# A change to a kernel

A Trainium2 kernel in raw Bass. Each change is traced through the code before it is run; then its result is given, and at the end why.

## The inputs

From the reference program:

~~~python
D_MODEL = 1024
BATCH = 1
SEQ = 512
DEPTH = 1
GRID_W = 64
CTX_LEN = 256
NA_HEADS = 8
NA_HEAD_DIM = 64
NA_WIDTH = NA_HEADS * NA_HEAD_DIM
NA_KH = 8
NA_KW = 16
NA_QB_W = 16
NA_KB_W = NA_QB_W + NA_KW
NA_NCB = GRID_W // NA_QB_W
HG_HEADS = 4
HG_DK = 128
HG_WIDTH = HG_HEADS * HG_DK
HG_CHUNK = 64
MIX_WIDTH = NA_WIDTH + HG_WIDTH
IN_COLS = 3 * NA_WIDTH + 5 * HG_WIDTH
PEER_HEADS = 8
PEER_NKEYS = 128
PEER_EXPERTS = PEER_NKEYS * PEER_NKEYS
PEER_TOPK = 16
PEER_DQ = 256
PEER_BLOCK = 128
N_MOD = 6
EPS = 1e-6
DEPTH_2 = 2
N_MEM = 256
HEAD_DIM = 64
N_MEM_HEADS = 4
MEM_WIDTH = N_MEM_HEADS * HEAD_DIM
CONV_WIDTH = D_MODEL - MEM_WIDTH
CONV_K = 3
N_Q_HEADS = CONV_WIDTH // HEAD_DIM
N_KV_HEADS = 4
GROUP = N_Q_HEADS // N_KV_HEADS
Q_WIDTH = N_Q_HEADS * HEAD_DIM
KV_WIDTH = N_KV_HEADS * HEAD_DIM
A_PROJ = 3 * CONV_WIDTH + MEM_WIDTH
B_PROJ = Q_WIDTH + MEM_WIDTH
WINDOW = 128
BLOCK = 128
REL_BUCKETS = 32
REL_MAX_DIST = 128
N_A = DEPTH_2 // 2
N_B = DEPTH_2 - N_A
def setup_inputs(seed=0):
    out = dict(first_inputs(seed))
    for name, value in second_inputs(seed + 1).items():
        if name != "x":
            out[name + "_2"] = value
    return out
def setup_inputs(seed=0):
    import zlib
    import numpy as np
    out = dict(_drawn_inputs(seed))
    spreads = {}
    factors = {'b_mod': 3.397,
     'norm1': 3.205,
     'na_rpb': 8.0,
     'hg_lb': 3.259,
     'hg_norm': 4.134,
     'kv_norm_2': 6.553,
     'b_sinks_2': 8.0,
     'mem_norm_2': 8.0}
    for name, (base, spread) in spreads.items():
        noise = np.random.default_rng([zlib.crc32(name.encode()), seed]).standard_normal(out[name].shape)
        drawn = base * np.exp(spread * noise) if base else spread * noise
        out[name] = jnp.asarray(drawn.astype(out[name].dtype))
    for name, factor in factors.items():
        out[name] = (out[name] * factor).astype(out[name].dtype)
    return out
~~~

## The kernel

This version passes the check below. Parts that the changes do not touch are left out, as marked.

~~~python
from contextlib import ExitStack
import collections
import math
import numpy as np
import concourse.bass as bass
from concourse import mybir
from concourse.alu_op_type import AluOpType as ALU
ACT = mybir.ActivationFunctionType
AX = mybir.AxisListType
F32 = mybir.dt.float32
F32R = mybir.dt.float32r
U32 = mybir.dt.uint32
ds = bass.ds
P = 128
D, T, L, MEM = 1024, 512, 256, 256
KC = D // P
# ... lines 17 to 27 left out
PE_H, NKEYS, TOPK = 8, 128, 16
KV_H, GROUP, SWA_H = 4, 3, 12
# ... lines 30 to 42 left out
def bucket_starts():
# ... lines 44 to 47 left out
    bucket = np.where(dist < half, dist, np.minimum(far, BUCKETS - 1))
    return [int(np.argmax(bucket >= b)) if (bucket >= b).any() else MAXD for b in range(BUCKETS)] + [MAXD]
class Chain:
    def __init__(self, engine, sem):
        self.engine, self.sem, self.done, self.turn = engine, sem, 0, 0
    def __call__(self, ins):
        self.done = self.done + 1
        ins.then_inc(self.sem, 1)
        self.engine.wait_ge(self.sem, self.turn + self.done)
    def loop(self, i, per):
        self.before, self.per, self.turn, self.done = self.done, per, i * per + self.done, 0
    def end(self, turns):
        assert self.done == self.per, (self.done, self.per)
        self.done, self.turn = self.before + turns * self.per, 0
def program(nc, io, out):
    whole = ExitStack()
    where = {}
    def sb(name, shape, dt=F32, on=whole):
        tensor = on.enter_context(nc.sbuf_tensor(name, shape, dt))
        where[name] = nc.sbuf_base - 4 * math.prod(shape[1:])
        return tensor
    def sem(name):
        return whole.enter_context(nc.semaphore(name))
# ... lines 71 to 89 left out
    w_landed = [sem(f"w_landed{u}") for u in range(SLOTS)]
    mm_done = [sem(f"mm_done{u}") for u in range(SLOTS)]
# ... lines 92 to 94 left out
        sp.nop(nofuse=True)
# ... lines 96 to 106 left out
    hi_ready = [sem(f"hi_ready{u}") for u in range(SPLIT)]
    split_done = [sem(f"split_done{u}") for u in range(SPLIT)]
    rhs_hi_ready, rhs_ready = sem("rhs_hi_ready"), sem("rhs_ready")
# ... lines 110 to 113 left out
        sp.nop(nofuse=True)
# ... lines 115 to 123 left out
    def weights(w, c0, n=P):
        return w[ds(c0, P), :].rearrange("p (k n) -> p k n", n=n)
# ... lines 126 to 128 left out
    with front:
        MODW = 2 * P
        M_FIRST, M_ALL = 8, 6 * D // MODW
        w_hi = sb("fr_w_hi", [P, 3, KC, P], F32R, on=front)
        w_lo = sb("fr_w_lo", [P, 3, KC, P], F32R, on=front)
        x_hi = sb("fr_x_hi", [P, KC, T], F32R, on=front)
# ... lines 135 to 147 left out
        def load_qkv(sp, r):
            for u in range(3):
                load_split(sp, u, r, (wslot[:, u, :, :], weights(io["w_in"], r * P + u * NA_H * DH)))
# ... lines 151 to 153 left out
        first_q, first_z, first_vT = early[:, 0:T], early[:, T:T + T + L], early[:, T + T + L:T + 2 * (T + L)]
        with ExitStack() as local:
# ... lines 156 to 167 left out
            c_rows = sb("na_c_rows", [P, D], on=local)
            rstd_c = sb("na_rstd_c", [P, L], on=local)
            qT = wring[:, 3 * D:4 * D].rearrange("p (a t) -> p a t", a=2)
            kT = wring[:, 4 * D:4 * D + 2 * (T + L)].rearrange("p (a t) -> p a t", a=2)
# ... lines 172 to 176 left out
            def mod_tile(m):
                return (first_ring if m < M_FIRST else later_ring)[m % 4].rearrange("p (k n) -> p k n", n=MODW if m < M_FIRST else D)
            c_in, c_ready, mod_dotted = stage_sem("na_c_in"), stage_sem("na_c_ready"), stage_sem("na_mod_dotted")
            consts_in, x_in, mod_in = sem("consts_in"), [sem(f"x_in{n}") for n in range(3)], [sem(f"mod_in{u}") for u in range(4)]
            padded, silu_ready, x_squared, x_added, x_rooted = [stage_sem(f"na_{x}") for x in ("padded", "silu_ready", "x_squared", "x_added", "x_rooted")]
            mod_used, mod_evac, mod_summed, gained = sem("mod_used"), sem("mod_evac"), sem("mod_summed"), sem("mod_gained")
# ... lines 183 to 227 left out
            with nc.Block() as block:
                @block.sync
                def _(sp):
                    def load_mod(m):
# ... lines 232 to 237 left out
                        src = weights(io["w_mod"], m * P, MODW) if m < M_FIRST else io["w_mod_rows"][(m - M_FIRST) * MODW:(m - M_FIRST + 1) * MODW, :].rearrange("(j p) n -> p j n", p=P)
                        sp.dma_start(mod_tile(m), src).then_inc(mod_in[m % 4], 16)
                    def load_bias(r):
                        if r >= 2:
                            sp.wait_ge(logits, 2 * BLOCKS * (r - 1))
                        sp.dma_start(bias[:, r % 2, 0:ZERO, :], io["na_bias"][r * P:(r + 1) * P, :].rearrange("p (s n) -> p s n", s=ZERO)).then_inc(bias_in[r % 2], 16)
                    sp.dma_start(const[:, :], io["const_small"]).then_inc(consts_in, 16)
                    for half in range(2):
                        sp.dma_start(xT[:, 4 * half:4 * half + 4, :], io["x"][:, half * 4 * T:(half + 1) * 4 * T].rearrange("p (k t) -> p k t", t=T)).then_inc(x_in[half], 16)
                    sp.dma_start(ctxT, io["ctx"].rearrange("p (k t) -> p k t", t=L)).then_inc(x_in[2], 16)
                    sp.dma_start(c_rows[:, :], io["c_row"].broadcast_to([P, D])).then_inc(c_in, 16)
# ... lines 249 to 267 left out
                    for u, column in enumerate(HG_FIRST):
                        load_split(sp, u, PAIRS, (wslot[:, u, :, :], weights(io["w_in"], HG_COL0 + column * HG_WIDTH)))
                    for m in range(19, M_ALL):
                        load_mod(m)
                    for u, column in enumerate((2, 4)):
                        load_split(sp, u, PAIRS + 1, (wslot[:, u, :, :], weights(io["w_in"], HG_COL0 + column * HG_WIDTH)))
# ... lines 274 to 391 left out
                def _(act):
# ... lines 393 to 399 left out
                    def stage(r, j):
# ... lines 401 to 408 left out
                        elif j >= PIECES:
                            dst = {HQ: first_q, HF: first_z[:, 0:T], HFC: first_z[:, T:], HV: first_vT[:, 0:T], HVC: first_vT[:, T:]}[j]
# ... lines 411 to 454 left out
                    act.activation(rstd[:, :], ps[:, 4, :], ACT.Ln, scale=1.0 / D, bias=eps[:, 0:1]).then_inc(x_rooted, 1)
                    act.wait_ge(x_added, KC + 4)
                    act.activation(rstd_c[:, :], ps[:, 5, 0:L], ACT.Ln, scale=1.0 / D, bias=eps[:, 0:1]).then_inc(x_rooted, 1)
# ... lines 458 to 542 left out
                    link(last)
                    full(0)
                    for k in range(2 * KC):
                        if k + 1 < 2 * KC:
                            full(k + 1)
                        low(k)
                    split_lo(dve, parts, 0, 1)
                    split_lo(dve, parts, 1, 1)
                    for n in range(UNITS + 1):
                        if n < UNITS:
                            logit(n)
                        if n:
                            prob(n - 1)
                        split_at(n, lambda u, r: split_lo(dve, parts, u, r))
                        if n > UNITS - 2:
                            split_lo(dve, parts, n - (UNITS - 1), PAIRS + 1)
                        if n == 0:
                            dve.wait_ge(c_ready, 1)
                        if n < M_ALL - M_FIRST:
                            mod_dots(M_FIRST + n)
                    dve.wait_ge(mod_dotted, 2 * (M_ALL - M_FIRST))
                    late, bias_at = mod[:, 2 * M_FIRST:, 0], ROWS_A["b_mod"] + 2 * M_FIRST
                    link(dve.tensor_tensor(late, late, vA[:, bias_at:ROWS_A["b_mod"] + 6 * KC], ALU.add))
                    dve.scalar_tensor_tensor(gain2[:, :], mod[:, 4 * KC:5 * KC, 0], 1.0, vA[:, ROWS_A["norm2"]:ROWS_A["norm2"] + KC], ALU.add, ALU.mult)
            end_ring(3, PAIRS)
            rhs_chunks[0] += 2 * KC
            for u in range(3):
                his[u] += PAIRS
                splits[u] += PAIRS
        def over(holder, name, at, shape):
# ... lines 573 to 578 stand in the diff
        head_rest = sem("wo_head_rest")
        rest_done, rest_added, rest_squared, rest_total, rest_rooted = sem("wo_rest_done"), sem("wo_rest_added"), sem("wo_rest_squared"), sem("wo_rest_total"), sem("wo_rest_rooted")
        def first_sum(n, last=False):
            return ps[:, n // 2, n % 2 * P:(n % 2 + 1) * P] if last else ps[:, n // 4, n % 4 * P:(n % 4 + 1) * P]
        HEAD_BANK, HEAD_SUM = 6, 5
        def out_first(pe, n, chunks):
            for k in chunks:
                mm = pe.matmul(first_sum(n, k == KC - 1), out_w[n][:, k, :], yT[:, k, 0:P], start=k in (0, KC - 1), stop=k >= KC - 2)
            if k >= KC - 2:
                mm.then_inc(out_first_done, 1)
        def add_first(dve, n, last, to):
            dve.scalar_tensor_tensor(to, first_sum(n, last), mod[:, 2 * KC + n, 0:1], x_first[:, n, :], ALU.mult, ALU.add).then_inc(out_first_added, 1)
        def out_rest(pe, n, chunks):
            for k in chunks:
                mm = pe.matmul(ps[:, 4 + n % 4, 0:T - P], out_w[n][:, k, :], yT[:, k, P:], start=k == 0, stop=k == KC - 1)
            if k == KC - 1:
                mm.then_inc(rest_done, 1)
        with ExitStack() as local:
            DIAG = 32
            LAYERS = LEVELS - 1
            FINE = 2
            flat = lambda x: x.rearrange("p a n -> p (a n)")
            cut = flat(xT[:, :, :])[:, 0:LEVELS * T].rearrange("p (l t) -> p l t", t=T)
            next_q = flat(xT[:, :, :])[:, LEVELS * T:]
            z = flat(hT[:, :, :])[:, 0:2 * (T + L)].rearrange("p (d t) -> p d t", d=2)
            f = flat(hT[:, :, :])[:, 2 * (T + L):4 * (T + L)].rearrange("p (d t) -> p d t", d=2)
            kd0 = flat(hT[:, :, :])[:, 4 * (T + L):5 * (T + L)]
            block_ = flat(hT[:, :, :])[:, 5 * (T + L):5 * (T + L) + NCH * DIAG].rearrange("p (c t) -> p c t", t=DIAG)
            q_key = flat(memT[:, :, :])
            q = q_key[:, 0:T]
            key = q_key[:, T:].rearrange("p (d t) -> p d t", d=2)
            b = wring[:, 3 * D:3 * D + 2 * (T + L)].rearrange("p (d t) -> p d t", d=2)
            kdT = wring[:, 3 * D + 2 * (T + L):3 * D + 3 * (T + L)].rearrange("p (t n) -> p t n", n=P)
            vT = wring[:, 3 * D + 3 * (T + L):3 * D + 4 * (T + L)]
# ... lines 613 to 637 left out
            PIECES = 6
            COLUMN = {Q: 0, F0: 1, F1: 2, V: 3, G: 4}
            WEIGHT = {Q: 0, F0: 1, V: 2, F1: 3, G: 4}
            STEPS = 5 * HG_H
            assert tuple(COLUMN[j] for j in (Q, F0, V)) == HG_FIRST
            GROUPS = (range(0, 4), range(4, LEVELS))
            assert CH == P and NA_H * DH // P + HG_H == KC
            def place(n):
                return n % 3, n // 3
            def piece_bank(r, j):
                return 2 * (j % 2) if r == 0 else 0
            def halves(x, n, d):
                half = CH >> (n + 1)
                y = x.rearrange("p (b e j) -> p b e j", e=2, j=half)
                lo, hi = y[:, :, 0, :], y[:, :, 1, :]
                return (hi, lo, lo[:, :, half - 1:half]) if d == 0 else (lo, hi, hi[:, :, 0:1])
            def both(x, n, q_at, k_at):
                half = CH >> (n + 1)
                return bass.AP(x.tensor, x.offset + q_at, [list(x.ap[0]), [k_at - q_at, 2], [2 * half, T // (2 * half)], [1, half]])
            with nc.Block() as block:
                @block.sync
                def _(sp):
                    sp.dma_start(go[:, :, :].rearrange("p a t -> p (a t)"), io["const_go"]).then_inc(go_in, 16)
                    sp.dma_start(pairs[:, :, :].rearrange("p a t -> p (a t)"), io["const_pairs"]).then_inc(masks_in, 16)
                    for r in range(1, HG_H):
                        for j in (Q, F0, V, F1, G):
                            u, t = place(5 * r + WEIGHT[j])
                            load_split(sp, u, t, (wslot[:, u, :, :], weights(io["w_in"], r * DK + HG_COL0 + COLUMN[j] * HG_WIDTH)))
                    for part, u in enumerate((0, 1)):
                        sp.wait_ge(mm_done[u], turns[u] + (STEPS - 1 - u) // 3 + 1)
                        sp.nop(nofuse=True)
# ... lines 669 to 674 stand in the diff
                        sp.dma_start(wslot[:, side, :, :], weights(io["wq"], side * P)).then_inc(w_landed[side], 16)
                @block.tensor
                def _(pe):
                    def piece(r, j):
                        bank = piece_bank(r, j)
                        if r:
                            pe.wait_ge(staged, PIECES * r + j - (j == F0))
                        elif j == VT:
                            pe.wait_ge(staged, V + 1)
                        elif j >= 2:
                            pe.wait_ge(staged, j - 1)
                        if j == VT:
                            for t in range(TT + LT):
                                mm = pe.transpose(ps[:, bank + t // 4, t % 4 * P:(t % 4 + 1) * P], (vT if r else first_vT)[:, t * P:(t + 1) * P], ident[:, :])
                            mm.then_inc(turned_v, 1)
                            return
                        u, t = place(5 * r + WEIGHT[j])
                        pe.wait_ge(split_done[u], splits[u] + t + 1)
                        if r and j == F0:
                            three_pass(pe, ps[:, bank + 1, 0:L], u, c_hi, c_lo)
                            pe.wait_ge(staged, PIECES * r + j)
                        mm = three_pass(pe, ps[:, bank, :], u, x_hi, x_lo)
                        if j in (F1, V) or j == F0 and r == 0:
                            mm = three_pass(pe, ps[:, bank + 1, 0:L], u, c_hi, c_lo)
                        mm.then_inc(mm_done[u], 1)
                    def turn_keys(i, d):
                        pe.wait_ge(kd_ready, 2 * i + d + 1)
                        if i or d:
                            pe.wait_ge(kdT_ready, 2 * i + d)
                        if i and d == 0:
                            pe.wait_ge(head_done, i)
# ... lines 706 to 816 left out
                def _(act):
# ... lines 818 to 853 left out
                    def queries(i):
# ... lines 855 to 858 left out
                        act.activation(q, next_q if i else first_q, ACT.Silu).then_inc(gates, 1)
# ... lines 860 to 1113 left out
        with ExitStack() as local:
            sq_first = sb("wo_sq", [P, KC, P], on=local)
            with nc.Block() as block:
                @block.sync
                def _(sp):
                    sp.dma_start(xT[:, :, P:], io["x"].rearrange("p (k t) -> p k t", t=T)[:, :, P:]).then_inc(x_rest_in, 16)
                    sp.dma_start(memT[:, :, :], io["mem"].rearrange("p (k t) -> p k t", t=MEM)).then_inc(mem_in, 16)
# ... lines 1121 to 1137 left out
                def _(act):
# ... lines 1139 to 1146 left out
                    act.activation(rstd[:, 0:P], ps[:, 7, T - P:], ACT.Ln, scale=1.0 / D, bias=eps[:, 0:1]).then_inc(out_total, 1)
# ... lines 1148 to 1157 left out
    FIRST = 5
    ROUTES = list(range(FIRST, PE_H)) + list(range(FIRST))
    WQ_USES = 1 + PE_H // 2
    def load_wq(sp, pair, it, h):
        for side in range(2):
            u = 2 * pair + side
            load_weights(sp, u, it, (wslot[:, u, :, :], weights(io["wq"], (2 * h + side) * P)))
    n2_scaled, n2_out = sem("n2_scaled"), sem("n2_out")
    local = whole
    RING = 14
    HK = PE_H * TOPK
    GROUPS = 4
    PER = P // GROUPS
    ROUND = PER // 8
    ROUNDS, TOKENS = PER // ROUND, GROUPS * ROUND
    PITCH = PER - ROUND
    ring = sb("pe_ring", [P, RING, D], on=local)
    FIRST_RING, OUT_RING, OUT_FREE = 5, 10, 28
    htok = sb("pe_htok", [P, TT, D], on=local)
    assert where["pe_ring"] + 4 * OUT_RING * D == where["fr_x_lo"] and where["pe_htok"] == where["fr_c_hi"]
    spot = sb("pe_spot", [P, 2, GROUPS, (ROUND + 1) * PER - ROUND], on=local)
    idx = sb("pe_idx", [P, TT, HK], U32, on=local)
    idxf = sb("pe_idxf", [P, 2, HK], on=local)
    vidx = sb("pe_vidx", [P, 2, P], U32, on=local)
    g = sb("pe_g", [P, TT, HK], on=local)
    dots = sb("pe_dots", [P, 2, HK], on=local)
    wgt = sb("pe_wgt", [P, 2, HK], on=local)
    PAIR = 2
    soft = sb("pe_soft", [P, PAIR, TOPK], on=local)
    total = sb("pe_total", [P, PAIR], on=local)
    iota16 = sb("pe_iota16", [P, TOPK + 1], on=local)
    HT = T // 2
    work = sb("la_work", [P, 10 * HT], on=local)
    flat = lambda x: x.rearrange("p a n -> p (a n)")
# ... lines 1192 to 1198 stand in the diff
    def within(holder, name, at, shape, dt=F32):
        return nc.alloc_sbuf_tensor_at(name, shape, dt, offset=where[holder] + 4 * at)
    qT = within("la_w_hi", "pe_qT", 0, [P, 2, T])
    keysT = within("la_w_hi", "pe_keysT", 2 * T, [P, 2, 2, NKEYS])
    STAIR = 8
    CAND = TOPK + 7 * STAIR + 8
    cand = within("la_w_hi", "pe_cand", 3 * T, [P, PAIR, CAND])
    place_t, place_e, place_d = [within("la_w_hi", f"pe_place_{x}", 3 * T + PAIR * CAND + n * PAIR * TOPK, [P, PAIR, TOPK]) for n, x in enumerate("ted")]
    match = within("la_w_hi", "pe_match", 4 * T, [P, 2, PAIR * TOPK, TOPK])
    top, itopf, placef = [within("la_w_hi", f"pe_{x}", 6 * T + n * 64, [P, 2, PAIR, TOPK]) for n, x in enumerate(("top", "itopf", "placef"))]
    itop, place = [within("la_w_hi", f"pe_{x}", 6 * T + n * 64, [P, 2, PAIR, TOPK], U32) for n, x in ((3, "itop"), (4, "place"))]
    picked = within("la_w_hi", "pe_picked", 6 * T + 5 * 64, [P, 2, PAIR * TOPK])
    best, pos = within("la_w_hi", "pe_best", 6 * T + 6 * 64, [P, PAIR, TOPK]), within("la_w_hi", "pe_pos", 6 * T + 6 * 64 + 32, [P, PAIR, TOPK], U32)
    h_hi, h_lo, b_hi, b_lo = [within(holder, f"la_{x}", at, [P, KC, HT], F32R) for holder, x, at in
                              (("hT", "h_hi", 0), ("hT", "h_lo", KC * HT), ("yT", "b_hi", 0), ("yT", "b_lo", KC * HT))]
    w_raw, w_lo = within("wring", "la_w_raw", 0, [P, RAW, KC, P]), within("wring", "la_w_lo", 0, [P, RAW, KC, P], F32R)
    q_near, q_far = wring[:, 5 * D:6 * D].rearrange("p (i n) -> p i n", n=HT), htok[:, 1, :].rearrange("p (i n) -> p i n", n=HT)
    kT = sb("la_k", [P, KV_H // 2, T], on=local)
    v = sb("la_v", [P, KV_H // 2, TT, P], on=local)
    area = lambda at, n: work[:, at * HT:(at + n) * HT].rearrange("p (i n) -> p i n", n=HT)
    spare = lambda at, n: flat(ring)[:, at * HT:(at + n) * HT].rearrange("p (i n) -> p i n", n=HT)
    s_atts = [x.rearrange("p (u b) n -> p u b n", b=2) for x in (area(0, 6), spare(12, 6))]
    pTs = [x.rearrange("p (u b) n -> p u (b n)", b=2) for x in (area(6, 4), spare(18, 4))]
    v_raws = [area(4, 2), spare(22, 2)]
    biases = [within("hT", "sw_bias", 0, [P, SWA_H, 2 * P]), spare(0, SWA_H)]
    u_cv, made_cv, taps_cv, y_cv, out_cv = area(0, 2), area(2, 1), area(3, 2), area(5, 1), area(6, 2)
    gated = sb("la_gated", [P, 2 + HT], on=local)
    g_ff, up_ff, silu_ff, hid_ff = area(0, 2), area(2, 2), area(4, 2), area(6, 2)
    o_fins = [spare(28, KC), area(0, KC)]
    sqr1, total1 = spare(24, 2), spare(26, 1)[:, 0, :]
    SQR = 2
    sqr = sb("la_sqr", [P, SQR, HT], on=local)
    rstd2 = sb("la_rstd2", [P, HT], on=local)
    carry = sb("la_carry", [P, CONV // P, 2], on=local)
# ... lines 1233 to 1240 stand in the diff
                                                              sem("pe_vidx_turned"), sem("pe_vidx_ready"))
    dot_done, gelu_done, wgt_done, wgt_turned, spot_ready, v_used = (sem("pe_dot_done"), sem("pe_gelu_done"), sem("pe_wgt_done"), sem("pe_wgt_turned"),
                                                               sem("pe_spot_ready"), sem("pe_v_used"))
    y_out, y_turned, y_added, y_squared, y_summed = sem("pe_y_out"), sem("pe_y_turned"), sem("pe_y_added"), sem("pe_y_squared"), sem("pe_y_summed")
    st_landed, st_hi, st_lo, st_used = [sem(f"st_landed{u}") for u in range(RAW)], sem("st_hi"), sem("st_lo"), sem("st_used")
    st_free = [sem(f"st_free{u}") for u in range(7)]
    x_scaled, sq_done, ss_added, rooted, h_hi_in, h_lo_in, b_hi_in, b_lo_in = (sem("la_x_scaled"), sem("la_sq_done"), sem("la_ss_added"), sem("la_rooted"),
                                                                      sem("la_h_hi_in"), sem("la_h_lo_in"), sem("la_b_hi_in"), sem("la_b_lo_in"))
    cv_made, silu_done, hid_done, v_turned, v_ready, bias_in = (sem("cv_made"), sem("ff_silu_done"), sem("ff_hid_done"), sem("sw_v_turned"),
                                                          sem("sw_v_ready"), sem("sw_bias_in"))
    at_first, at_scored, at_logits, at_exps, at_probs, at_turned, at_pT, at_weighed = [sem(f"at_{x}") for x in
                                                                            ("first", "scored", "logits", "exps", "probs", "turned", "pT", "weighed")]
    sq1_done, sq1_added, ss1_done = sem("la_sq1_done"), sem("la_sq1_added"), sem("la_ss1_done")
    o_ready, o_stored, la_v, la_a = sem("la_o_ready"), sem("la_o_stored"), sem("la_v_chain"), sem("la_a_chain")
    mem_tiles = [(layer * 4 + side * 2 + pair) * P for side in range(2) for layer in range(2) for pair in range(2)]
    UNITS = [[[0], [1], [2, 3], [4, 5], [6, 7]]] + [[[0, 1], [2, 3], [4, 5], [6, 7]]] * (TT - 1)
    COUNTED = [sum(len(u) for u in UNITS[:t]) for t in range(TT + 1)]
    UNIT_U = 2 * TOPK
    GROUPS_U, GROUP_U, GROUP_V = 7, 8, 10
    EARLY, HEAD, IN_PSUM = GROUPS_U * GROUP_U, 26, 8
    AHEAD, STEP, LAG = 14, 3, 5
    TURN_AT, SUM_AT, SQUARES_AT = (96, 84), (16, 32), 60
    def gathers():
        v_next = P - 4 * UNIT_U // 2 - 3 * 12
        for j in range(P):
            yield "u", 0, j
        for j in range(v_next):
            yield "v", 0, j
        for j in range(P):
            yield "u", 1, j
# ... lines 1271 to 1301 left out
    assert len(TURN) == 2 * TT * P
# ... lines 1303 to 1313 left out
    row_spaces = ([ring[:, k, :] for k in range(RING)] + [within("hT", f"pe_more{k}", k * D, [P, D])[:, :] for k in range(4)]
                  + [kT[:, :, :].rearrange("p a n -> p (a n)"), v[:, :, :, :].rearrange("p c t n -> p (c t n)"), htok[:, 2, :], htok[:, 3, :]])
    land = [sem(f"pe_land{k}") for k in range(len(row_spaces))]
    def slots_of_gathers():
        free, uses, plan = collections.deque((k, None) for k in [*range(FIRST_RING), *range(FIRST_RING + 1, OUT_RING), FIRST_RING]), [0] * len(row_spaces), []
# ... lines 1319 to 1322 left out
            slot, was = free.popleft()
            while slot >= RING and n >= MORE[slot - RING][1]:
                slot, was = free.popleft()
            uses[slot] += 1
            plan.append((slot, uses[slot], was))
            free.append((slot, n))
        return plan
    GATHERS = slots_of_gathers()
    def row(n):
        return row_spaces[GATHERS[n][0]]
    def landed_row(eng, n):
        slot, uses, _ = GATHERS[n]
        eng.wait_ge(land[slot], 16 * uses)
    def used_before(n):
        kinds = [kind for kind, _, _ in ORDER[:n]]
        return kinds.count("u"), kinds.count("v")
    def rows_left(eng, n):
        dotted, summed = used_before(n)
        eng.wait_ge(dot_done, dotted)
        eng.wait_ge(v_used, summed)
    def runs_of(t):
        runs = [[0]]
        for j in range(1, P):
            if TURN["v", t, j] == TURN["v", t, j - 1] + 1 and len(runs[-1]) < GROUPS:
                runs[-1].append(j)
            else:
                runs.append([j])
        return runs
    def sum_bank(t, half):
        return 0 if t == 3 and half else 2
# ... lines 1353 to 1359 stand in the diff
        return ps[:, 2 + side, P:2 * P]
    def routed(eng, t, h):
        eng.wait_ge(idx_ready, COUNTED[t] + [h in u for u in UNITS[t]].index(True) + 1)
    class Beside:
        def __init__(self, *lines):
            self.tick, self.lines = 0, [[next(steps), steps] for steps in lines]
        def until(self, at):
            while self.lines:
                line = min(self.lines, key=lambda x: x[0])
                if line[0] > at:
                    return
                line[0] = next(line[1], None)
                if line[0] is None:
                    self.lines.remove(line)
        def __call__(self, share=1):
            self.tick += share
            self.until(self.tick * LAST / (TICKS - KC))
        def rest(self):
            self.until(1e9)
    CT = CONV // P
    PAIRS = 2
    FF_GROUPS = [range(0, 7), range(7, 14), range(14, FT)]
    FF_STEPS = []
    for at, group in enumerate(FF_GROUPS):
        FF_STEPS += [("in", f) for f in group[at > 0:]]
        FF_STEPS += [("in", f) for f in FF_GROUPS[at + 1][:1]] if at + 1 < len(FF_GROUPS) else []
        FF_STEPS += [("out", group)]
    N_FF = 2 * FT + KC * len(FF_GROUPS)
    MEM_UNITS, SWA_UNITS = 2 * PAIRS, SWA_H
    AT_MIX, AT_OUT0, AT_FF0 = 0, 3 * CT + PAIRS, 3 * CT + PAIRS + KC
# ... lines 1390 to 1430 left out
    OUT_ORDER = [[list(range(KC)), [CT, CT + 1] + list(range(CT))],
                 [[0, 1, 2, 6, 3, 7, 4, 5], [CT, CT + 1] + list(range(CT))]]
    def out_chunk(p, block_, c):
        return b_chunks(p, 2 * block_) + (KC if block_ else 0) + OUT_ORDER[p][block_].index(c)
    def b_chunks(p, stage):
        per = [CT + PAIRS, FT, KC + SWA_H // 2 + PAIRS, FT]
        return p * sum(per) + sum(per[:stage])
    def q_of(i):
        return q_near[:, i, :] if i < 4 else q_far[:, i - 4, :]
    def units_of(p, block_):
        mem = [(True, pr, tt) for pr in range(PAIRS) for tt in range(2)]
        return mem if block_ == 0 else mem + [(False, i, tt) for i in range(SWA_H // 2) for tt in range(2)]
    def unit_base(p, block_):
        return p * UNITS_ALL + block_ * MEM_UNITS
    def blocks_of(p, unit):
        mem, i, tt = unit
        return (0, 1) if mem or 2 * p + tt else (1,)
    def kv_chunks(p, i):
        return (range(2 * i, min(2 * i + 2, KC)) if p else range(i, min(i + 1, KC)))
    def rooted_at(p, norm):
        return [(0, -1), (0, 0), (0, 1), (0, 2), (0, 3), (1, -1), (1, 0), (0, 4), (1, 1), (1, 2), (1, 3), (1, 4)].index((p, norm)) + 1
    def h_chunks(p, norm):
        return (p * 4 + norm) * KC
    with nc.Block() as block:
        @block.sync
        def _(sp):
            def load_keys(parity, h):
                sp.dma_start(keysT[:, parity, :, :], io["keys"][h * P:(h + 1) * P, :].rearrange("p (s k) -> p s k", s=2)).then_inc(keys_in, 16)
            load_keys(0, 0)
            load_wq(sp, 1, 0, 1)
# ... lines 1461 to 1470 stand in the diff
                if i < 2:
                    sp.wait_ge(first_scored, i + 1)
                else:
                    sp.wait_ge(scored, i - 1)
                load_keys(i % 2, h)
            for n, c0 in enumerate(mem_tiles):
                load_weights(sp, n % 4, WQ_USES + n // 4, (wslot[:, n % 4, :, :], weights(io["mem_kv"], c0)))
            def tile(n, w, c0, nk=KC):
                if n >= RAW:
                    sp.wait_ge(st_used, n - RAW + 1)
                elif n < 4:
                    sp.wait_ge(mm_done[n], turns[n] + WQ_USES + len(mem_tiles) // 4)
                else:
                    routed(sp, TT - 1, PE_H - 1)
                sp.nop(nofuse=True)
                sp.dma_start(raw(n, nk), weights(w, c0)).then_inc(st_landed[n % RAW], 16)
            def ff_tiles(n, layer):
                for kind, which in FF_STEPS:
                    if kind == "in":
                        tile(n, io["gate"], (layer * FT + which) * P)
                        tile(n + 1, io["up"], (layer * FT + which) * P)
                        n += 2
                    else:
                        down = io["down"][layer * D:(layer + 1) * D, which[0] * P:(which[-1] + 1) * P]
                        for j in range(KC):
                            tile(n, down, j * P, len(which))
                            n += 1
            def store(p, k):
                sp.wait_ge(o_ready, p * KC + k + 1)
                sp.dma_start(out[k * P:(k + 1) * P, p * HT:(p + 1) * HT], o_fins[p][:, k, :]).then_inc(o_stored, 16)
            for p in range(2):
                n = p * PRODUCTS
                for pr in range(PAIRS):
                    tile(n, io["a_in"], (3 * CT + pr) * P)
                    n += 1
                for i in range(CT):
                    for c in (i, 2 * CT + i, CT + i):
                        tile(n, io["a_in"], c * P)
                        n += 1
                for j in range(KC):
                    tile(n, io["a_out"], j * P)
# ... lines 1512 to 1517 left out
                if p:
# ... lines 1519 to 1521 left out
                    sp.dma_start(biases[1], io["swa_bias"].rearrange("p (h n) -> p h n", h=SWA_H)).then_inc(bias_in, 16)
                for kind, i in QKV[p]:
                    tile(n, io["b_q"] if kind == "q" else io["w_kv"], (i + 2 * (kind == "v")) * P)
                    n += 1
                if p == 0:
                    sp.wait_ge(st_used, AT_KV)
                    sp.nop(nofuse=True)
                    sp.dma_start(biases[0][:, :, :], io["swa_bias"].rearrange("p (h n) -> p h n", h=SWA_H)).then_inc(bias_in, 16)
                for j in range(KC):
                    tile(n, io["b_out"], j * P)
# ... lines 1532 to 1537 left out
        def _(pool):
            def slot_free(n):
# ... lines 1540 to 1542 left out
                    pool.wait_ge(dot_done if kind == "u" else v_used, t * P + j + 1)
                elif n and RING <= slot < RING + 4:
                    pool.wait_ge(s_ready, PE_H)
                    pool.wait_ge(h_left, TT - 1)
                elif OUT_RING <= slot < RING:
                    pool.wait_ge(rest_done, KC)
                elif slot == FIRST_RING:
                    pool.wait_ge(first_scored, FIRST)
                elif FIRST_RING < slot < OUT_RING:
                    pool.wait_ge(first_q, 2 * ((slot - FIRST_RING + 1) // 2))
                elif n and slot >= RING + 6:
                    pool.wait_ge(dot_done, (slot - RING - 3) * HK)
            pool.memset(spot[:, :, :, :], 0.0).then_inc(spot_clear, 1)
            for n, (kind, t, j) in enumerate(gathers()):
                slot_free(n)
                if kind == "u":
                    if j % TOPK == 0:
                        routed(pool, t, j // TOPK)
                    pool.nop(nofuse=True)
                    pool.indirect_dma_start(row(n), None, io["u"], bass.IndirectOffsetOnAxis(idx[:, t, j:j + 1], 0)).then_inc(land[GATHERS[n][0]], 16)
                else:
                    if j == 0:
                        pool.wait_ge(vidx_ready, t + 1)
                    pool.nop(nofuse=True)
                    at = token(j)
                    pool.indirect_dma_start(row(n), None, io["v"], bass.IndirectOffsetOnAxis(vidx[:, t % 2, at:at + 1], 0)).then_inc(land[GATHERS[n][0]], 16)
        @block.tensor
        def _(pe):
            def first_query(h):
                if h < 2:
# ... lines 1573 to 1579 stand in the diff
                    if h == 0:
                        pe.wait_ge(n2_out, k + 1)
                    for side in range(2):
                        mm = pe.matmul(first_q_of(h, side), first_weights(h, side)[:, k, :], hT[:, k, 0:P], start=k == 0, stop=k == KC - 1)
                        if k == KC - 1 and h < 2:
                            mm.then_inc(mm_done[2 * h + side], 1)
                        elif k == KC - 1:
                            mm.then_inc(first_q, 1)
            def first_score(h):
# ... lines 1589 to 1595 stand in the diff
                    mm = pe.matmul(first_s_of(h, side), qT[:, side, h % 2 * P:(h % 2 + 1) * P], keys, start=True, stop=True)
                mm.then_inc(first_scored, 1)
            def add_rest_square(n):
                if n == 0:
                    pe.wait_ge(first_s, FIRST)
                pe.wait_ge(rest_squared, n + 1)
                mm = pe.matmul(ps[:, 3, 0:T - P], ones[:, :], hT[:, n, P:], start=n == 0, stop=n == KC - 1)
                if n == KC - 1:
                    mm.then_inc(rest_total, 1)
            def add_mem_squares(first):
                if first == 0:
                    pe.wait_ge(first_s, FIRST)
                for g in (first, first + 1):
                    pe.wait_ge(mem_squared, g + 1)
                    for half in range(2):
                        mm = pe.matmul(ps[:, 2, 0:MEM], ones[:, :], mem_sq[g % 2][:, half * MEM:(half + 1) * MEM], start=g + half == 0, stop=g + half == 4)
                    mm.then_inc(mem_summed, 1)
            def route(i, h):
                col0 = P if h < FIRST else 0
                if i:
                    pe.wait_ge(q_ready, 2 * i)
                for side in range(2):
                    weights_in(pe, 2 * (i % 2) + side, 1 + i // 2)
                for side in range(2):
                    u = 2 * (i % 2) + side
                    for k in range(KC):
                        if i == 0:
                            pe.wait_ge(n2_out, KC + k + 1)
                        mm = pe.matmul(ps[:, 4 + side, col0:], wslot[:, u, k, :], hT[:, k, col0:], start=k == 0, stop=k == KC - 1)
                    mm.then_inc(mm_done[u], 1)
# ... lines 1626 to 1761 left out
            def attention(p, block_, n, midway=lambda s: None):
                units, base = units_of(p, block_), unit_base(p, block_)
                s_att, pT, out_bank = s_atts[p], pTs[p], out_banks[p]
                def score(u):
# ... lines 1766 to 1774 left out
                    for b in range(2):
                        rows = slice(64 * b, 64 * b + 64)
                        if mem:
                            keys = mem_kv[rows, block_, i * MEM:(i + 1) * MEM]
                        else:
                            now = 2 * p + tt
                            keys = kT[rows, i // GROUP, (now - 1 + blocks[0]) * P:(now + 1) * P]
                        if b:
                            pe.wait_ge(at_first, base + u + 1)
                        mm = pe.matmul(score_bank(p, u)[:, b * HT + blocks[0] * P:(b + 1) * HT], q[rows, tt * P:(tt + 1) * P], keys, start=True, stop=True)
# ... lines 1785 to 2014 left out
        def _(act):
            link = Chain(act, la_a)
            def route(i, h):
                col0 = P if h < FIRST else 0
                for side in range(2):
# ... lines 2020 to 2023 left out
                    else:
                        act.wait_ge(first_scored, FIRST)
# ... lines 2026 to 2031 left out
            def first_out(h):
                if h >= 2:
                    act.wait_ge(first_scored, h - 1)
                for side in range(2):
                    if h < 2:
                        projected(act, 2 * h + side, 0)
                    else:
                        act.wait_ge(first_q, 2 * (h - 2) + side + 1)
                    act.activation(qT[:, side, h % 2 * P:(h % 2 + 1) * P], first_q_of(h, side), ACT.Copy).then_inc(first_q_out, 1)
            def first_left(h):
                act.wait_ge(first_scored, h + 1)
                for side in range(2):
                    last = act.activation(s_of[0][:, h, side, :], first_s_of(h, side), ACT.Copy)
                last.then_inc(first_s, 1)
# ... lines 2046 to 2054 left out
            def rest_roots():
                act.wait_ge(mem_summed, 4)
                act.activation(rstd2[:, :], ps[:, 2, 0:MEM], ACT.Ln, scale=1.0 / D, bias=eps[:, 1:2]).then_inc(rest_rooted, 1)
                act.wait_ge(rest_total, 1)
                act.activation(rstd[:, P:], ps[:, 3, 0:T - P], ACT.Ln, scale=1.0 / D, bias=eps[:, 0:1]).then_inc(rest_rooted, 1)
# ... lines 2060 to 2078 left out
            def place_weights(t, r):
                act.wait_ge(wgt_turned, t + 1)
                if t == 0 and r == 0:
                    act.wait_ge(spot_clear, 1)
# ... lines 2083 to 2129 left out
            def root(p, norm):
# ... lines 2131 to 2138 left out
                link(act.activation(rstd[:, cols], bank, ACT.Ln, scale=1.0 / D, bias=eps[:, e:e + 1]))
# ... lines 2140 to 2321 left out
            for h in range(2, FIRST):
# ... lines 2323 to 2391 left out
        def _(dve):
            link = Chain(dve, pe_v)
            def best_keys(t, heads):
                n = len(heads)
                for h in heads:
                    if t == 0 and h < FIRST:
                        dve.wait_ge(first_s, h + 1)
# ... lines 2399 to 2438 left out
            def experts(t, u, heads):
# ... lines 2440 to 2461 left out
                dve.scalar_tensor_tensor(idx[:, t, cols], picked[:, 0, 0:n * TOPK], float(NKEYS), picked[:, 1, 0:n * TOPK], ALU.mult, ALU.add)
                if t >= 2:
                    dve.wait_ge(vidx_turned, t - 1)
                dve.scalar_tensor_tensor(idxf[:, t % 2, cols], picked[:, 0, 0:n * TOPK], float(NKEYS), picked[:, 1, 0:n * TOPK], ALU.mult, ALU.add).then_inc(idx_ready, 1)
# ... lines 2466 to 2888 left out
def na_bias_table(rpb):
# ... lines 2890 to 2893 left out
    for b in (0, 1, NA_NB - 1):
# ... lines 2895 to 2898 left out
        at.append([np.where(inside, h * NDR * NDC + entry, rpb.size) for h in range(NA_H)])
    at = np.asarray(at).reshape(3, NA_H // 2, 2, P, NA_KH * 2 * NA_KW).transpose(1, 3, 2, 0, 4)
    return padded[at].reshape(NA_H // 2 * P, -1)
def swa_bias_table(rel):
# ... lines 2903 to 2907 left out
    at = np.stack([np.where(inside, bucket * SWA_H + h, rel.size) for h in range(SWA_H)], 1)
# ... lines 2909 to 2913 left out
def layout(inputs):
# ... lines 2915 to 2919 left out
    out = {
# ... lines 2921 to 2927 left out
        "w_mod": tiled(a["w_mod"][0][:, :2 * D], 2 * P), "w_mod_rows": a["w_mod"][0][:, 2 * D:].T, "c_row": a["c"].reshape(1, D), "w_in": tiled(a["w_in"][0]), "w_out": tiled(a["w_out"][0]),
        "na_bias": na_bias_table(a["na_rpb"][0]), "swa_bias": swa_bias_table(a["rel_bias_2"]),
        "wq": tiled(a["peer_wq"][0]), "keys": a["peer_keys"][0].transpose(0, 3, 1, 2).reshape(PE_H * DK, 2 * NKEYS), "u": a["peer_u"][0], "v": a["peer_v"][0],
# ... lines 2931 to 2937 left out
def kernel(**inputs):
# ... lines 2939 to 2941 left out
    arrays, io = {}, {}
    for name, a in layout(inputs).items():
        arrays[f"in_{name}"] = a
        io[name] = nc.dram_tensor(f"in_{name}", a.shape, mybir.dt.from_np(a.dtype), kind="ExternalInput").ap()
    out = nc.dram_tensor("out", (D, T), F32, kind="ExternalOutput").ap()
    program(nc, io, out)
    r = run_bass_kernel_spmd(nc, [arrays], core_ids=[0])
    return np.ascontiguousarray(r.results[0]["out"].reshape(D, T).T).reshape(1, T, D)
~~~

## The check

Each version is built for the chip and then run in the instruction-level simulator with its race detector on. The run must end, and the outputs must be finite and agree with the reference within bounds. A version can fail by a data race, a semaphore race, a deadlock, NaN or inf, wrong values, a read of memory that it has not written, or a refusal by the build. The simulator fills memory that was never written with NaN and refuses most reads of bytes that still belong to an earlier tile. The race detector takes semaphore waits and drains, with what follows from them, as order. Queue order serves between TensorE's matmuls and transposes, except in the row-tile case below; on another engine it does not order a compute instruction's write after an earlier compute instruction's read, whatever the distance. It also counts as data races, when nothing orders them, two engines on one PSUM bank and 32-partition quadrant, reads included; two matmuls from different row tiles of one tiling mode into one bank and quadrant; and two Pool instructions in which different Q7 cores both read or both write the same 16 partitions, the cores being counted from each operand's start partition. A wait on an engine's compute instruction covers its earlier compute instructions. Most reads of SBUF or PSUM bytes last written under another tensor's name are refused, padding included.

## Change 1, to the kernel above

~~~diff
--- before.py
+++ after.py
@@ -573,6 +573,9 @@
             return nc.alloc_sbuf_tensor_at(name, shape, F32, offset=where[holder] + 4 * at)
         out_w = [over("fr_c_hi", f"wo_w{n}", n * D, [P, KC, P]) for n in range(4)] + [over("fr_x_lo", f"wo_w{n}", (n - 4) * D, [P, KC, P]) for n in range(4, KC)]
         x_first = over("fr_w_lo", "wo_x_first", D, [P, KC, P])
+        ahead_w = [over("fr_x_hi", f"wo_wq{n}", n * D, [P, KC, P]) for n in range(4)]
+        ahead_keys = over("fr_w_lo", "wo_keys", 2 * D, [P, 3, 2, NKEYS])
+        first_ahead = sem("wo_first_ahead")
         assert where["fr_c_lo"] == where["fr_c_hi"] + 4 * 2 * D
         out_in, x_first_in, x_rest_in, mem_in = [sem("wo_in0"), sem("wo_in1")], sem("wo_x_first_in"), sem("wo_x_rest_in"), sem("wo_mem_in")
         out_first_done, out_first_added, out_squared, out_total = sem("wo_first_done"), sem("wo_first_added"), sem("wo_squared"), sem("wo_total")
@@ -669,6 +672,10 @@
                         for n in range(4 * part, 4 * part + 4):
                             sp.dma_start(out_w[n][:, :, :], weights(io["w_out"], n * P)).then_inc(out_in[part], 16)
                     sp.dma_start(x_first[:, :, :], io["x"].rearrange("p (k t) -> p k t", t=T)[:, :, 0:P]).then_inc(x_first_in, 16)
+                    for n in range(4):
+                        sp.dma_start(ahead_w[n][:, :, :], weights(io["wq"], (4 + n) * P)).then_inc(first_ahead, 16)
+                    for n in range(3):
+                        sp.dma_start(ahead_keys[:, n, :, :], io["keys"][(2 + n) * P:(3 + n) * P, :].rearrange("p (s k) -> p s k", s=2)).then_inc(first_ahead, 16)
                     for side in range(2):
                         sp.wait_ge(split_done[side], splits[side] + (STEPS - 1 - side) // 3 + 1)
                         sp.nop(nofuse=True)
@@ -1192,7 +1199,7 @@
     s_of = [x.rearrange("p (h s n) -> p h s n", h=PE_H, s=2) for x in
             (work[:, 0:2 * D], flat(yT[:, 0:4, :]), flat(yT[:, 4:8, :]), wring[:, 4 * D:6 * D])]
     ytok = htok[:, 0, :]
-    first_keysT = ring[:, FIRST_RING, :].rearrange("p (h s k) -> p h s k", s=2, k=NKEYS)
+    first_keysT = ahead_keys
     dot_tokens = [flat(ps[:, bank:bank + 2, :]) for bank in (0, 4, 6)]
     RAW, BANKS = 5, 3
     parts_hi = sb("la_w_hi", [P, SPLIT, KC, P], F32R, on=local)
@@ -1233,8 +1240,9 @@
     mx, nmx, es, den, rden = [sb(f"la_{x}", [P, 3, 2], on=local) for x in ("mx", "nmx", "es", "den", "rden")]
     mem_sq = [sqr[:, :, :].rearrange("p s n -> p (s n)"), work[:, 8 * HT:10 * HT]]
     mem_squared, mem_summed, mem_scaled = sem("mem_squared"), sem("mem_summed"), sem("mem_scaled")
-    first_w = [sem(f"pe_first_w{h}") for h in range(2, FIRST)]
-    first_keys, first_q, first_q_out, first_scored, first_s, spot_clear = [sem(f"pe_{x}") for x in ("first_keys", "first_q", "first_q_out", "first_scored", "first_s", "spot_clear")]
+    first_w = sem("pe_first_w")
+    assert FIRST == 5 and where["pe_ring"] + 4 * (FIRST_RING + 1) * D == where["fr_x_hi"] and where["pe_ring"] + 4 * FIRST_RING * D == where["fr_w_lo"] + 4 * 2 * D
+    first_q, first_q_out, first_scored, first_s, spot_clear = [sem(f"pe_{x}") for x in ("first_q", "first_q_out", "first_scored", "first_s", "spot_clear")]
     keys_in, q_ready, scored, s_ready, h_turned, h_left, mem_left, tokens_in, iota_in = (sem("pe_keys_in"), sem("pe_q_ready"), sem("pe_scored"), sem("pe_s_ready"),
                                                                       sem("pe_h_turned"), sem("pe_h_left"), sem("pe_mem_left"), sem("pe_tokens_in"), sem("pe_iota_in"))
     soft_arg, soft_exp, idx_ready, pe_v, vidx_turned, vidx_ready = (sem("pe_soft_arg"), sem("pe_soft_exp"), sem("pe_idx_ready"), sem("pe_chain"),
@@ -1353,7 +1361,7 @@
     def first_weights(h, side):
         if h < 2 or h == 4:
             return wslot[:, 2 * min(h, 2) + side, :, :]
-        return ring[:, FIRST_RING + 1 + 2 * (h - 2) + side, :].rearrange("p (k n) -> p k n", n=P)
+        return ahead_w[2 * (h - 2) + side]
     def first_q_of(h, side):
         return ps[:, 2 + side, 0:P]
     def first_s_of(h, side):
@@ -1461,10 +1469,9 @@
             sp.dma_start(iota16[:, :], io["const_iota16"]).then_inc(iota_in, 16)
             sp.wait_ge(keys_in, 16)
             load_keys(1, 1)
-            for h in range(2, FIRST):
-                for side in range(2):
-                    sp.dma_start(first_weights(h, side), weights(io["wq"], (2 * h + side) * P)).then_inc(first_w[h - 2], 16)
-                sp.dma_start(first_keysT[:, h - 2, :, :], io["keys"][h * P:(h + 1) * P, :].rearrange("p (s k) -> p s k", s=2)).then_inc(first_keys, 16)
+            h = FIRST - 1
+            for side in range(2):
+                sp.dma_start(first_weights(h, side), weights(io["wq"], (2 * h + side) * P)).then_inc(first_w, 16)
             for i, h in enumerate(ROUTES):
                 load_wq(sp, i % 2, 1 + i // 2, h)
                 sp.wait_ge(keys_in, 16 * (i + 2))
@@ -1573,7 +1580,9 @@
                     for side in range(2):
                         weights_in(pe, 2 * h + side, 0)
                 else:
-                    pe.wait_ge(first_w[h - 2], 32)
+                    pe.wait_ge(first_ahead, 16 * 7)
+                    if h == FIRST - 1:
+                        pe.wait_ge(first_w, 32)
                 if h:
                     pe.wait_ge(first_s, h)
                 for k in range(KC):
@@ -1589,7 +1598,7 @@
                 if h < 2:
                     pe.wait_ge(keys_in, 16 * (h + 1))
                 else:
-                    pe.wait_ge(first_keys, 16 * (FIRST - 2))
+                    pe.wait_ge(first_ahead, 16 * 7)
                 for side in range(2):
                     pe.wait_ge(first_q_out, 2 * h + side + 1)
                     keys = keysT[:, h, side, :] if h < 2 else first_keysT[:, h - 2, side, :]
~~~

### Trace

1. The hunks in order.
- Hunk 1: new tensors `wo_wq0..3` (`ahead_w`, [P, 8, 128] fp32) over `fr_x_hi`, `wo_keys` (`ahead_keys`, [P, 3, 2, 128]) over `fr_w_lo` at `2 * D`; new semaphore `first_ahead`.
- Hunk 2: seven DMAs on the sync queue of the HG block, filling `ahead_w[0..3]` and `ahead_keys[:, 0..2]`, each +16 on `first_ahead`.
- Hunk 3: `first_keysT` becomes `ahead_keys` instead of ring row 5.
- Hunk 4: `first_w` becomes one semaphore, `first_keys` goes, an address assert is added.
- Hunk 5: `first_weights` for h = 2, 3 returns `ahead_w[2 * (h - 2) + side]`.
- Hunk 6: the late loads for h = 2, 3 and the three key loads go; the h = 4 weight loads into `wslot` 4, 5 stay.
- Hunks 7, 8: TensorE waits on `first_ahead >= 112`, and on `first_w >= 32` for h = 4.

2. Does the new assert hold? Sizes per partition: `fr_w_hi` 12288 B, `fr_w_lo` 12288 B, `fr_x_hi` 8 × 512 × 4 = 16384 B. The passing assert gives ring + 40960 = `fr_x_lo`. The new one needs `fr_x_hi` = ring + 24576, and 24576 + 16384 = 40960, which fits if `x_lo` follows `x_hi`. Then `fr_w_lo` = ring + 24576 − 12288 = ring + 12288, and + 8192 = ring + 20480 = row 5. Both clauses agree with the printed allocation order; the allocation of `x_lo` is left out. `ahead_w` takes 4 × 4096 = 16384 B, exactly `x_hi`, ring rows 6 to 9. `ahead_keys` takes 3072 B at offsets 8192 to 11264 of `w_lo`, clear of `x_first` at 4096 to 8192. `over` allocates at fixed addresses, so the space total does not grow.

3. Do the loads carry the same data? Old: h = 2, 3 loaded `wq` tile `2 * h + side` = 4, 5, 6, 7. New: `ahead_w[n]` gets tile 4 + n, read at n = 2(h − 2) + side = 0, 1, 2, 3. Keys: `ahead_keys[:, n]` gets head 2 + n, read as `first_keysT[:, h - 2, side, :]` for h = 2, 3, 4. All tensors are fp32 on both sides, so the sync queue does no cast. The indices match.

4. What last reads the bytes that the new DMAs overwrite? The weight pieces of the HG block use `place(n) = n % 3, n // 3` for n = 0..19. For the last head, r = 3:
- Q: n = 15, u = 0, t = 5
- F0: n = 16, u = 1, t = 5
- V: n = 17, u = 2, t = 5
- F1: n = 18, u = 0, t = 6
- G: n = 19, u = 1, t = 6

Every piece runs `three_pass(..., u, x_hi, x_lo)` on TensorE and ends in `mm.then_inc(mm_done[u], 1)`. Slot 0 takes 7 pieces, slot 1 takes 7, slot 2 takes 6. The body of `three_pass` is left out; by its arguments it reads `x_hi` and slot u of the split weights, and offset 8192 of `w_lo` is slot 2.

5. Which waits precede the new DMAs? The loop `for part, u in enumerate((0, 1))` has `sp.wait_ge(mm_done[u], turns[u] + (STEPS - 1 - u) // 3 + 1)`: u = 0 gives 19 // 3 + 1 = 7, u = 1 gives 18 // 3 + 1 = 7. These are the last pieces of slots 0 and 1, F1 and G of r = 3, as counted in step 4. There is no wait on `mm_done[2]`. Is V of r = 3, the last reader of `w_lo` slot 2, covered? It is when TensorE issues V before G, since a wait on an engine's compute instruction covers its earlier compute instructions. The calls of `piece` are left out. The printed loads run in the order `(Q, F0, V, F1, G)`, and `piece` waits on `staged >= PIECES * r + j`, a count that rises piece by piece. V reads `x_lo`, and for V also `c_hi`, `c_lo`; the existing `out_w` loads overwrite those after these same two waits, so V must already precede the awaited pieces for those lines to be ordered. All TensorE reads of `x_hi` come from the same `three_pass` calls that read `x_lo`. The wait on G closes both `x_hi` and `w_lo` slot 2.

6. Earlier writers of these bytes. `split_lo` on VectorE fills `w_lo` slot 2, and TensorE waits `split_done[u]` before the piece, so that write precedes V and hence the DMA. Could a later user touch the bytes within the HG or output block? The trailing `wq` loads go to `wslot` 0, 1. `x_first` ends at 8192. `out_w` lies over `c_hi`, `c_lo` and `x_lo`. The `local` tensors of those blocks are allocated while `front` still holds `x_hi` and `w_lo`. None of the printed names overlaps.

7. The semaphore `first_ahead`. Seven DMAs, 7 × 16 = 112, and both waits ask for 112. The Trainium skill, page "DMA: Bandwidth & Descriptors", warns that a partial count on a semaphore shared by DMAs in flight can pass early; 112 is the full total, reachable only when all seven have landed. `first_w` receives two DMAs, and the wait for h = 4 is 32, again the total. Nothing the seven DMAs wait on depends on the later TensorE waits, so no cycle arises.

8. Names at the first read. The readers in `first_query` and `first_score` use `wo_wq*` and `wo_keys`, the names under which the DMAs wrote. `pe_ring` is allocated over the same bytes after `front` closes; allocation writes nothing. Is any ring row 5 to 9 written before those reads? `spare(...)` views cover them (`biases[1]` is rows 0 to 2, `s_atts[1]` rows 3 to 4.5, `pTs[1]` 4.5 to 5.5), but they serve p = 1, after the gathers. `out_w` is handled the same way across the same boundary, read under its own name with Pool guarded by `rest_done`.

9. The gathers into rows 5 to 9. Row 5: `pool.wait_ge(first_scored, FIRST)` follows the last key read, h = 4. Rows 6 to 9: `first_q >= 2 * ((slot - 5 + 1) // 2)` gives 2, 2, 4, 4, the ends of h = 2 and h = 3, whose weights sit in rows 6, 7 and 8, 9 by step 2. A gather writes the whole row under `pe_ring` before it is read. The DMA-to-gather order follows through TensorE's wait on `first_ahead`. These are sufficient for the new names.

10. Waits removed with hunk 6. The removed DMAs had no waits of their own; `sp.wait_ge(keys_in, 16)` stays. The h = 4 loads keep their place, with source tiles 8, 9 and slots 4, 5. `keys_in` counts are untouched. Other uses of `first_keys` or of `first_w` as a list do not appear in the printed lines.

11. Weighing. No fault follows from the printed lines. The riskiest new access is the write of `ahead_keys` over `w_lo` slot 2, with no wait on `mm_done[2]`; it is closed by the `mm_done[1]` wait for G of r = 3, given the piece order of step 5, whose calls are left out. The version is expected to pass; a data race there would be the next likeliest result.

Verdict before the run: it passes the check (chance of passing: 82 in 100).

### Result

The version passed the check.

## Why change 1 passed

A near version read memory that it had not written, or went out of bounds:

~~~text
RuntimeError: Attempt to read data for sbuf tensor pe_ring (id: 60) accessed memory that's potentially conflicting with
  - wo_wq0_2173 (line 573, 
~~~

From that version to this one:

~~~diff
--- before.py
+++ after.py
@@ -1200,5 +1200,5 @@
             (work[:, 0:2 * D], flat(yT[:, 0:4, :]), flat(yT[:, 4:8, :]), wring[:, 4 * D:6 * D])]
     ytok = htok[:, 0, :]
-    first_keysT = ring[:, FIRST_RING, :].rearrange("p (h s k) -> p h s k", s=2, k=NKEYS)
+    first_keysT = ahead_keys
     dot_tokens = [flat(ps[:, bank:bank + 2, :]) for bank in (0, 4, 6)]
     RAW, BANKS = 5, 3
@@ -1362,5 +1362,5 @@
         if h < 2 or h == 4:
             return wslot[:, 2 * min(h, 2) + side, :, :]
-        return ring[:, FIRST_RING + 1 + 2 * (h - 2) + side, :].rearrange("p (k n) -> p k n", n=P)
+        return ahead_w[2 * (h - 2) + side]
     def first_q_of(h, side):
         return ps[:, 2 + side, 0:P]
~~~

The change moves the loads of the `wq` tiles 4 to 7 and of three key tiles forward, into `ahead_w` and `ahead_keys`. These lie on the bytes of ring rows 6 to 9 and row 5, as the new assert states. The bytes are now written under the names `wo_wq0..3` and `wo_keys`, no longer under `pe_ring`.

The deciding rule comes from the check: most reads of SBUF or PSUM bytes last written under another tensor's name are refused. The near version kept the old views, `ring[:, FIRST_RING + 1 + 2 * (h - 2) + side, :]` and `ring[:, FIRST_RING, :]`. For h = 2, side = 0 the first view is row 6, the bytes of `wo_wq0`. That is the pair in the message: a read of `pe_ring` against `wo_wq0_2173`, likely the first matmul of `first_query(2)`. The key view would likely be refused next, against `wo_keys` (not run).

This version reads through `return ahead_w[2 * (h - 2) + side]` and `first_keysT = ahead_keys`, so reader and writer share a name. In the original kernel the DMAs wrote through the ring views themselves. The addresses are equal either way, so the refusal concerns names, not data. The simulator pass settles nothing about the chip.

The trace in hindsight. Step 8 decided it: the readers use the names the DMAs wrote. One detail there is false: "`s_atts[1]` rows 3 to 4.5, `pTs[1]` 4.5 to 5.5" offered as views that "cover" rows 5 to 9. With HT = 256, four units make a row. Only `pTs[1]` of those three reaches row 5; offsets 5.5 to 6.75 and 7 to 9 (rows 7 and 8) belong to `spare(22, 2)`, `spare(24, 2)`, `spare(26, 1)` and `spare(28, KC)`, which the step did not list, and no printed `spare` view covers unit 27 or row 9. Its claim that such views come after the gathers rested on left-out lines. Steps 2, 4 and 5 also rested on left-out lines: the `x_lo` allocation, `three_pass`, the order of `piece`. Step 5 is also loose where it puts all the `out_w` loads after both waits: `out_w[0..3]`, over `c_hi` and `c_lo`, follow only the `mm_done[0]` wait, while `out_w[4..7]` and the new loads follow both. The pass settles the assert and shows no race on `w_lo` slot 2 in the simulator.

To carry over. When a load moves to a new tensor placed at a fixed address over bytes that an older tensor also names, check that every reader uses the new tensor's name, since the check refuses most reads through the old view even at the same address.
